# A change to a kernel

A Trainium2 kernel in raw Bass for eight cores. Each change is traced through the code before it is run; then its result is given, and at the end why.

## The inputs

From the reference program:

~~~python
D_MODEL = 2048
BATCH = 1
SEQ = 256
DEPTH = 1
CHUNK = 64
MEM_LEN = 256
Q_BLOCK = 128
TOKEN_BLOCK = 128
EPS = 1e-6
ROPE_THETA = 10000.0
A_WIDTH = D_MODEL // 2
A_HEADS = 8
A_HEAD_DIM = A_WIDTH // A_HEADS
IDX_HEADS = 16
IDX_DIM = 64
TOP_K_MAX = 256
POOL_WIDTH = D_MODEL // 4
POOL_WINDOWS = (2, 4, 8, 16)
POOL_GROUP = POOL_WIDTH // 4
M_WIDTH = D_MODEL // 4
M_HEADS = 4
M_HEAD_DIM = M_WIDTH // M_HEADS
IN_SPLITS = (A_WIDTH, A_WIDTH, A_WIDTH, IDX_HEADS * IDX_DIM, IDX_DIM, IDX_HEADS, POOL_WIDTH, M_WIDTH)
IN_WIDTH = 3 * A_WIDTH + IDX_HEADS * IDX_DIM + IDX_DIM + IDX_HEADS + POOL_WIDTH + M_WIDTH
MIX_WIDTH = A_WIDTH + POOL_WIDTH + M_WIDTH
PEER_HEADS = 8
N_KEYS = 128
N_EXPERTS = N_KEYS * N_KEYS
PEER_TOPK = 16
PEER_KEY_DIM = 256
kernel_name = 'hybrid_dsa_pool_mem_peer_block'
_drawn_inputs = setup_inputs
def setup_inputs(seed: int = 0) -> dict:
    key = jax.random.key(seed)
    ks = jax.random.split(key, 20)
    f32 = jnp.float32
    def nrm(k, shape, scale):
        return jax.random.normal(k, shape, f32) * scale
    def gain(k, shape):
        return 1.0 + 0.02 * jax.random.normal(k, shape, f32)
    L = DEPTH
    return {
        'x': jax.random.normal(ks[0], (BATCH, SEQ, D_MODEL), f32),
        'mem': jax.random.normal(ks[1], (BATCH, MEM_LEN, D_MODEL), f32),
        'attn_norm_gain': gain(ks[2], (L, D_MODEL)),
        'w_in': nrm(ks[3], (L, D_MODEL, IN_WIDTH), D_MODEL ** -0.5),
        'q_norm_gain': gain(ks[4], (L, A_HEAD_DIM)),
        'k_norm_gain': gain(ks[5], (L, A_HEAD_DIM)),
        'pool_w': nrm(ks[6], (L, len(POOL_WINDOWS), POOL_GROUP, POOL_GROUP), POOL_GROUP ** -0.5),
        'pool_scale': gain(ks[7], (L, POOL_WIDTH)),
        'mem_norm_gain': gain(ks[8], (L, D_MODEL)),
        'w_mem_kv': nrm(ks[9], (L, D_MODEL, 2 * M_WIDTH), D_MODEL ** -0.5),
        'mq_norm_gain': gain(ks[10], (L, M_HEAD_DIM)),
        'mk_norm_gain': gain(ks[11], (L, M_HEAD_DIM)),
        'w_out': nrm(ks[12], (L, MIX_WIDTH, D_MODEL), MIX_WIDTH ** -0.5),
        'ffn_norm_gain': gain(ks[13], (L, D_MODEL)),
        'peer_w_q': nrm(ks[14], (L, D_MODEL, PEER_HEADS * PEER_KEY_DIM), D_MODEL ** -0.5),
        'peer_sub_keys_1': nrm(ks[15], (L, N_KEYS, PEER_KEY_DIM // 2), (PEER_KEY_DIM // 2) ** -0.5),
        'peer_sub_keys_2': nrm(ks[16], (L, N_KEYS, PEER_KEY_DIM // 2), (PEER_KEY_DIM // 2) ** -0.5),
        'peer_u': nrm(ks[17], (L, N_EXPERTS, D_MODEL), D_MODEL ** -0.5),
        'peer_v': nrm(ks[18], (L, N_EXPERTS, D_MODEL), 0.5),
    }
def setup_inputs(seed=0):
    import zlib
    import numpy as np
    out = dict(_drawn_inputs(seed))
    spreads = {}
    factors = {'q_norm_gain': 14.053,
     'k_norm_gain': 11.666,
     'mem_norm_gain': 6.411,
     'mq_norm_gain': 6.713,
     'mk_norm_gain': 7.367,
     'pool_scale': 8.0,
     'ffn_norm_gain': 5.012}
    for name, (base, spread) in spreads.items():
        noise = np.random.default_rng([zlib.crc32(name.encode()), seed]).standard_normal(out[name].shape)
        drawn = base * np.exp(spread * noise) if base else spread * noise
        out[name] = jnp.asarray(drawn.astype(out[name].dtype))
    for name, factor in factors.items():
        out[name] = (out[name] * factor).astype(out[name].dtype)
    return out
~~~

## The kernel

This version passes the check below. Parts that the changes do not touch are left out, as marked.

~~~python
from contextlib import ExitStack
import concourse.bass as bass
from concourse import mybir
import numpy as np
F32 = mybir.dt.float32
F32R = mybir.dt.float32r
U32 = mybir.dt.uint32
ALU = mybir.AluOpType
ACT = mybir.ActivationFunctionType
AX_X = mybir.AxisListType.X
CORES = 8
P = 128
D = 2048
S = 256
T = S // CORES
J = P // T
SB = S // P
KT = D // P
C = D // J
EPS = 1e-6
A_HEADS, M_HEADS, IDX_HEADS, DH = 8, 4, 16, 128
POOL_WINDOWS = (2, 4, 8, 16)
PEER_HEADS, N_KEYS, TOPK = 8, 128, 16
N_EXPERTS = N_KEYS * N_KEYS
GROUPS = PEER_HEADS // J
PICKS = GROUPS * TOPK
SHARED = (8, 4)
NOWHERE = 65536.0
SEL_W = T + J * T
HALO = max(POOL_WINDOWS)
OWN = HALO + T
KI_W = 64 + IDX_HEADS
ATT_TOPK = 64
ATT_SCALE = 128.0 ** -0.5
IDX_SCALE = 64.0 ** -0.5
NOT_ADMISSIBLE = -1e38
TAKEN = -3e38
MASKED = -1e30
EARLY = [("ident", P), ("gain_a", KT), ("pad_early", 48)]
SEL = [("sel", SEL_W)]
LATE = [("gain_m", KT), ("adm", S // 64), ("rope_k", SB * 2 * 64), ("rope_q", 2 * 64),
        ("iota", TOPK), ("pool_w", J * P), ("keys", 2 * N_KEYS), ("pad_late", 28)]
SPREAD = [("head_gain", 4 * DH), ("pool_scale", P), ("resid", C)]
WIDTH = dict(EARLY + SEL + LATE + SPREAD)
FIRST, N_EARLY, N_CONST = {}, 0, 0
# ... lines 46 to 48 left out
N_EARLY = FIRST["sel"]
N_LATE, N_SPREAD = FIRST["sel"] + SEL_W, FIRST["head_gain"]
UNITS = []
# ... lines 52 to 57 left out
N_WEIGHTS = len(UNITS)
UNITS += [(f"{_x}{_g}", _i) for _x in "uv" for _g in range(GROUPS) for _i in range(TOPK)]
AT = {u: n for n, u in enumerate(UNITS)}
IS_U = [u[0] in ("u0", "u1") for u in UNITS]
PE_COUNT = [sum(not x for x in IS_U[:n + 1]) for n in range(len(UNITS))]
U_COUNT = [sum(IS_U[:n + 1]) for n in range(len(UNITS))]
UNIT = 2048
SLOTS = 10
EXTRA_BEFORE = {AT["km", 1]: ["ownT", "kz", "kT"], AT["km", 2]: ["x_rows0", "x_rows1"],
                AT["vm", 0]: ["mem_rows0", "mem_rows1"]}
EXTRA = [x for n in sorted(EXTRA_BEFORE) for x in EXTRA_BEFORE[n]]
SLOT_OF, FREED, LOADS = [], [], []
NOT_GATHERED = [SLOTS + EXTRA.index(x) for x in ("mem_rows0", "mem_rows1")]
# ... lines 71 to 86 left out
def build(nc, a, out):
    with ExitStack() as ctx:
        def sb(name, shape, dt=F32):
            return ctx.enter_context(nc.sbuf_tensor(name, shape, dt))[tuple(slice(None) for _ in shape)]
        def sem(name):
            return ctx.enter_context(nc.semaphore(name))
# ... lines 93 to 95 left out
        with ExitStack() as split:
            def sb_split(name, shape):
                return split.enter_context(nc.sbuf_tensor(name, shape, F32R))[tuple(slice(None) for _ in shape)]
# ... lines 99 to 110 left out
        w_ki = sb("w_ki", [P, KT, KI_W])
        ownT = sb("ownT", [P, KT, SEL_W])
        spare_b = region_b[:, KT * P:]
        spare_k = kT[:, A_HEADS // 2:, :].rearrange("p h s -> p (h s)")
        def const(name):
            return cst[:, FIRST[name]:FIRST[name] + WIDTH[name]]
        ident, gain_a, gain_m, adm = const("ident"), const("gain_a"), const("gain_m"), const("adm")
# ... lines 118 to 179 left out
        h_res = spare_b[:, 1536:2048]
# ... lines 181 to 186 left out
            def take(n):
                at[0] += n
                return r[:, at[0] - n:at[0]]
# ... lines 190 to 214 left out
        def cols(g):
            return slice(TOPK * (GROUPS - 1 - g), TOPK * (GROUPS - g))
        def shares(g):
            return slice(SHARED[0] * g, SHARED[0] * g + SHARED[g])
# ... lines 219 to 225 left out
        result = own1
        acc = ctx.enter_context(nc.psum_tensor("acc", [P, 4 * 512], F32))
        bank = [acc[:, i * 512:(i + 1) * 512] for i in range(4)]
        bank += [ctx.enter_context(nc.psum_tensor(f"bank{i}", [P, 512], F32))[:, :] for i in range(4, 8)]
# ... lines 230 to 235 left out
        gathered = [None if i in NOT_GATHERED else sem(f"gathered{i}") for i in range(SLOTS + len(EXTRA))]
        pe_used, u_used = sem("pe_used"), sem("u_used")
        ssq_done, var_done, std_done, rstd_done = sem("ssq_done"), sem("var_done"), sem("std_done"), sem("rstd_done")
        masks_done, sel_done = sem("masks_done"), sem("sel_done")
# ... lines 240 to 242 left out
        mt_psum, mt_evac = sem("mt_psum"), sem("mt_evac")
        own_in, wi_psum, wi_evac = sem("own_in"), sem("wi_psum"), sem("wi_evac")
        o_ssq_done, o_var_done, o_std = sem("o_ssq_done"), sem("o_var_done"), sem("o_std")
        ki_psum, ki_evac, ki_roped, ki_t, kiT_evac = (sem(x) for x in ("ki_psum", "ki_evac", "ki_roped", "ki_t", "kiT_evac"))
        wi_spread = sem("wi_spread")
        own1_evac, qi_roped, qi_t, qiT_evac = sem("own1_evac"), sem("qi_roped"), sem("qi_t"), sem("qiT_evac")
# ... lines 249 to 251 left out
        k_t, kT_evac = sem("k_t"), sem("kT_evac")
        logit_psum, logit_shift, prob_exp, sums_ready = (sem(x) for x in ("logit_psum", "logit_shift", "prob_exp", "sums_ready"))
        prob_t, probT_evac, ctx_psum, ctx_evac = sem("prob_t"), sem("probT_evac"), sem("ctx_psum"), sem("ctx_evac")
        qm_ssq_done = sem("qm_ssq_done")
        own2_evac, qm_var, qm_std, qm_ready = sem("own2_evac"), sem("qm_var"), sem("qm_std"), sem("qm_ready")
        own2_t, own2T_evac, pool_psum = sem("own2_t"), sem("own2T_evac"), sem("pool_psum")
        km_ssq_done, km_var, km_std, km_ready = (sem(x) for x in ("km_ssq_done", "km_var", "km_std", "km_ready"))
        km_t, kmT_evac = sem("km_t"), sem("kmT_evac")
        mprob_exp = sem("mprob_exp")
        mprob_t, mprobT_evac, ctxm_psum, ctxm_evac = sem("mprob_t"), sem("mprobT_evac"), sem("ctxm_psum"), sem("ctxm_evac")
        mix_ready, mix_pool, mix_t, mixT_evac = sem("mix_ready"), sem("mix_pool"), sem("mix_t"), sem("mixT_evac")
        h_done, h_ssq_done, h_sum, h_var_done, h_std, hn_done = (sem(x) for x in ("h_done", "h_ssq_done", "h_sum", "h_var_done", "h_std", "hn_done"))
        hn_t, hnT_evac, hrep_psum = sem("hn_t"), sem("hnT_evac"), sem("hrep_psum")
        pq_evac, pq_t, pqT_evac, pkey_psum, pkey_evac = (sem(x) for x in ("pq_evac", "pq_t", "pqT_evac", "pkey_psum", "pkey_evac"))
        experts_ready, pick_shift, pick_exp = sem("experts_ready"), sem("pick_shift"), sem("pick_exp")
        gelu_done, act_ready = sem("gelu_done"), sem("act_ready")
        numbers_done, list_psum, list_evac, v_marked = (sem(x) for x in ("numbers_done", "list_psum", "list_evac", "v_marked"))
        to_token_ready, to_token_used, shared_psum = (sem(x) for x in ("to_token_ready", "to_token_used", "shared_psum"))
        result_done, out_done = sem("result_done"), sem("out_done")
        dve_step = sem("dve_step")
        block = ctx.enter_context(nc.Block())
        place = [ring[:, i, :] for i in range(SLOTS)] + [{
            "ownT": ownT.rearrange("p k n -> p (k n)")[:, 0:UNIT], "kT": kT.rearrange("p h s -> p (h s)"),
            "kz": kz.rearrange("p b d -> p (b d)"),
            "x_rows0": x_rows[:, 0, :], "x_rows1": x_rows[:, 1, :],
            "mem_rows0": mem_rows[:, 0, :], "mem_rows1": mem_rows[:, 1, :]}[x] for x in EXTRA]
        last_use = {"ownT": (pe_used, PE_COUNT[AT["o2", 7]]), "kz": (k_t, 4), "kT": (logit_psum, 1), "x_rows0": (ctx_psum, 8),
                    "x_rows1": (ctx_psum, 8), "mem_rows0": (ctxm_psum, 4), "mem_rows1": (ctxm_psum, 4)}
        def slot(n):
            return place[SLOT_OF[n]]
        def slot_free(engine, n):
            m = FREED[n]
            if m in last_use:
                engine.wait_ge(*last_use[m])
            elif m is not None and IS_U[m]:
                engine.wait_ge(u_used, U_COUNT[m])
            elif m is not None:
                engine.wait_ge(pe_used, PE_COUNT[m])
        def unit_there(engine, n):
            filled = slot_in if n < N_WEIGHTS else gathered
            engine.wait_ge(filled[SLOT_OF[n]], 16 * LOADS[n])
        def quad(j):
            return slice(j * T, (j + 1) * T)
        @block.sync
        def _(sp):
            sp.dma_start(cst[:, 0:N_EARLY], a["c_early"]).then_inc(const_in, 16)
            for b in range(SB):
                sp.dma_start(x_rows[:, b, :], a["x"][b * P:(b + 1) * P, :]).then_inc(x_in[b], 16)
            for n in range(N_WEIGHTS):
                slot_free(sp, n)
                sp.dma_start(slot(n), a["w"][n]).then_inc(slot_in[SLOT_OF[n]], 16)
                if n == 0:
                    sp.dma_start(x_own, a["x_own"]).then_inc(own_in, 16)
                    sp.dma_start(sel, a["sel"]).then_inc(own_in, 16)
                if n == 2:
                    sp.dma_start(w_ki[:, :, :], a["w_ki"].rearrange("p (k n) -> p k n", k=KT)).then_inc(w_ki_in, 16)
                    sp.dma_start(cst[:, N_LATE:N_SPREAD], a["c_late"]).then_inc(late_in, 16)
                    sp.dma_start(head_gain_rows, a["head_gain"]).then_inc(rows_in, 16)
                    sp.dma_start(qr[0:J, :, :], a["pool_scale"].rearrange("j (g d) -> j g d", g=2)).then_inc(rows_in, 16)
                if n == AT["wo", 4]:
                    sp.wait_ge(score_psum, 1)
                    sp.wait_ge(qm_ssq_done, 1)
                    sp.dma_start(late_rows[:, 0:C + P], a["gain_f"]).then_inc(rows_in, 16)
                if n in (5, 6):
                    b = n - 5
                    if b == 0:
                        sp.wait_ge(o_ssq_done, 1)
                        sp.wait_ge(ssq_done, SB)
                    else:
                        sp.wait_ge(own_psum, 6)
                    sp.dma_start(mem_rows[:, b, :], a["mem"][b * P:(b + 1) * P, :]).then_inc(mem_in[b], 16)
            sp.wait_ge(result_done, 1)
            sp.dma_start(out, result[:, :]).then_inc(out_done, 16)
            sp.wait_ge(out_done, 16)
        @block.gpsimd
        def _(pool):
            pool.wait_ge(h_done, 1)
            pool.iota(numbers, [[1, P]], base=0, channel_multiplier=0, allow_small_or_imprecise_dtypes=True)
            pool.iota(place_of, [[P, PICKS]], base=0, channel_multiplier=1, allow_small_or_imprecise_dtypes=True).then_inc(numbers_done, 1)
            for g in range(GROUPS):
                pool.wait_ge(experts_ready, g + 1)
                for k in range(TOPK):
                    n = AT[f"u{g}", k]
                    slot_free(pool, n)
                    pool.indirect_dma_start(
                        out=slot(n), out_offset=None, in_=a["u"],
                        in_offset=bass.IndirectOffsetOnAxis(ap=routed[g]["e"][:, k:k + 1], axis=0),
                    ).then_inc(gathered[SLOT_OF[n]], 16)
            pool.wait_ge(v_marked, 1)
            for g in range(GROUPS):
                for k in range(TOPK):
                    n = AT[f"v{g}", k]
                    at = cols(g).start + k
                    slot_free(pool, n)
                    pool.indirect_dma_start(
                        out=slot(n), out_offset=None, in_=a["v"],
                        in_offset=bass.IndirectOffsetOnAxis(ap=v_expert[:, at:at + 1], axis=0),
                        bounds_check=N_EXPERTS - 1, oob_is_err=False,
                    ).then_inc(gathered[SLOT_OF[n]], 16)
        @block.tensor
        def _(pe):
            mm, tr = nc.tensor.matmul, nc.tensor.transpose
            def used(ins):
                ins.then_inc(pe_used, 1)
            def transpose_x():
                for m in range(8):
                    b, k0 = m // 4, 4 * (m % 4)
                    if m % 4 == 0:
                        pe.wait_ge(x_in[b], 16)
                    if m >= 4:
                        pe.wait_ge(xt_evac, m - 3)
                    for i in range(4):
                        ins = tr(bank[4 + m % 4][:, i * P:(i + 1) * P], x_rows[:, b, (k0 + i) * P:(k0 + i + 1) * P], ident)
                    ins.then_inc(xt_psum, 1)
            def transpose_mem(batches):
                for m in batches:
                    b, k0 = m % 2, 4 * (m // 2)
                    if m < 2:
                        pe.wait_ge(mem_in[b], 16)
                    else:
                        pe.wait_ge(mt_evac, m - 1)
                    for i in range(4):
                        ins = tr(bank[6 + m % 2][:, i * P:(i + 1) * P], mem_rows[:, b, (k0 + i) * P:(k0 + i + 1) * P], ident)
                    ins.then_inc(mt_psum, 1)
            def keys_unit(i):
                for kt in (2 * i, 2 * i + 1):
                    pe.wait_ge(w_lo_done, kt + 1)
                    for b in range(SB):
                        rows = slice(b * P, (b + 1) * P)
                        for x, w in ((XT_hi, w_hi), (XT_hi, w_lo), (XT_lo, w_hi)):
                            for half in range(2):
                                ins = mm(bank[2 * b + half], x[:, kt, rows], w[:, kt % 2, half * 512:(half + 1) * 512],
                                         start=kt == 0 and x is XT_hi and w is w_hi, stop=kt == KT - 1 and x is XT_lo)
                    if kt % 2 == 0:
                        ins.then_inc(keys_used, 1)
                used(ins)
            def own1_unit(kt):
                n = AT["o1", kt]
                unit_there(pe, n)
                for j in range(J):
                    ins = mm(bank[4][quad(j), :], ownT[:, kt, 0:T], slot(n)[:, j * 512:(j + 1) * 512],
                             start=kt == 0, stop=kt == KT - 1)
                used(ins)
            def own2_unit(i):
                n = AT["o2", i]
                if i == 0:
                    pe.wait_ge(own1_evac, 1)
                    pe.wait_ge(wi_evac, 1)
                unit_there(pe, n)
                w = slot(n).rearrange("p (k j n) -> p k j n", k=2, j=J)
                for kk in range(2):
                    kt = 2 * i + kk
                    for j in range(J):
                        mm(bank[4][quad(j), 0:P], ownT[:, kt, 0:T], w[:, kk, j, 0:P], start=kt == 0, stop=kt == KT - 1)
                    for j in range(J):
                        ins = mm(bank[5][quad(j), 0:P], ownT[:, kt, T * (j + 1):T * (j + 2)], w[:, kk, j, P:2 * P],
                                 start=kt == 0, stop=kt == KT - 1)
                used(ins)
            def mem_keys_unit(i):
                n = AT["km", i]
                if i == 0:
                    pe.wait_ge(k_evac, 4)
                    pe.wait_ge(mt_evac, 8)
                unit_there(pe, n)
                w = slot(n).rearrange("p (k n) -> p k n", k=4)
                for kk in range(4):
                    kt = 4 * i + kk
                    for b in range(SB):
                        ins = mm(bank[b], memT[:, kt, b * P:(b + 1) * P], w[:, kk, :], start=kt == 0, stop=kt == KT - 1)
                used(ins)
            pe.wait_ge(const_in, 16)
            transpose_x()
            pe.wait_ge(xt_evac, 8)
            pe.wait_ge(own_in, 32)
            for j in range(J):
                ins = mm(bank[4][quad(j), :], sel[:, 0:T], x_own[:, j * C:(j + 1) * C], start=True, stop=True)
            ins.then_inc(resid_psum, 1)
            keys_unit(0)
            pe.wait_ge(sel_done, 1)
            for m in range(6):
                if m >= 2:
                    pe.wait_ge(own_evac, m - 1)
                for i, k in enumerate(range(3 * m, min(3 * m + 3, KT))):
                    ins = mm(bank[6 + m % 2][:, i * SEL_W:(i + 1) * SEL_W], x_own[:, k * P:(k + 1) * P], sel_r, start=True, stop=True)
                ins.then_inc(own_psum, 1)
            pe.wait_ge(wki_lo_done, 1)
            for k in range(KT):
                mm(bank[5][:, 0:S], w_ki_split[:, k, :], XT_hi[:, k, :], start=k == 0, stop=False)
                ins = mm(bank[5][:, 0:S], w_ki_split[:, k, :], XT_lo[:, k, :], start=False, stop=k == KT - 1)
            ins.then_inc(ki_psum, 1)
            pe.wait_ge(own_evac, 6)
# ... lines 443 to 445 left out
            for i in range(1, 8):
                keys_unit(i)
                own1_unit(2 * i)
                own1_unit(2 * i + 1)
                if i == 1:
                    pe.wait_ge(ki_evac, 1)
                    for b in range(SB):
                        ins = mm(bank[5][:, S + b * 64:S + (b + 1) * 64], score[:, b * P:(b + 1) * P], fold, start=True, stop=True)
                    ins.then_inc(ki_psum, 1)
                    pe.wait_ge(rows_in, 32)
                    mm(bank[6], spread, head_gain_rows, start=True, stop=True)
                    mm(bank[7][:, 0:P], spread, pool_scale_rows, start=True, stop=True).then_inc(gains_psum, 1)
                if i == 2:
                    pe.wait_ge(ki_roped, 1)
                    for b in range(SB):
                        ins = tr(bank[6][:, b * P:(b + 1) * P], kidup[:, b, :], ident)
                    ins.then_inc(ki_t, 1)
                if i >= 4:
                    pe.wait_ge(kiT_evac, 1)
                    transpose_mem(range(2 * i - 8, 2 * i - 6))
            pe.wait_ge(ki_evac, 2)
            for k in range(KT):
                for j in range(J):
                    ins = mm(bank[5][quad(j), 384:388], ownT[:, k, 0:T], w_ki[:, k, 64 + 4 * j:68 + 4 * j],
                             start=k == 0, stop=k == KT - 1)
            ins.then_inc(wi_psum, 1)
            for i in range(3):
                own2_unit(i)
            mem_keys_unit(0)
            pe.wait_ge(qi_roped, 1)
            pe.wait_ge(mt_evac, 8)
            for c in range(2):
                ins = tr(bank[6][:, c * P:(c + 1) * P], qir[:, c * P:(c + 1) * P], ident)
            ins.then_inc(qi_t, 1)
            own2_unit(3)
            pe.wait_ge(qiT_evac, 1)
            pe.wait_ge(kiT_evac, 1)
            for hh in range(2):
                for c in range(2):
                    ins = mm(bank[6 + hh][:, c * S:(c + 1) * S], qiT[64 * hh:64 * hh + 64, c, :], kiT[64 * hh:64 * hh + 64, :],
                             start=True, stop=True)
            ins.then_inc(idx_psum, 1)
            own2_unit(4)
            pe.wait_ge(idx_relu, 2)
# ... lines 490 to 495 left out
            for g in range(2):
                ins = tr(bank[7][:, g * P:(g + 1) * P], qr[:, g, :], ident)
            ins.then_inc(q_t, 1)
            pe.wait_ge(qT_evac, 1)
            for m in range(4):
# ... lines 501 to 504 left out
                for h in range(4):
                    ins = tr(bank[6 + m % 2][:, h * P:(h + 1) * P], kz[:, b, (h0 + h) * P:(h0 + h + 1) * P], ident)
                ins.then_inc(k_t, 1)
            pe.wait_ge(kT_evac, 4)
            for g in range(2):
                for j in range(J):
                    ins = mm(bank[6][quad(j), g * S:(g + 1) * S], qT[:, g, quad(j)], kT[:, 4 * g + j, :], start=True, stop=True)
            ins.then_inc(logit_psum, 1)
            for i in range(5, 8):
# ... lines 514 to 522 left out
            tr(bank[7][:, 0:P], qmz, ident)
            tr(bank[7][:, P:2 * P], dz, ident).then_inc(own2_t, 1)
            pe.wait_ge(probT_evac, 2)
            for m in range(8):
# ... lines 527 to 541 left out
            def values_unit(i):
                n = AT["v", i]
                unit_there(pe, n)
                pe.wait_ge(ctx_evac, i + 1)
                w = slot(n).rearrange("p (k n) -> p k n", k=2)
                for kk in range(2):
                    kt = 2 * i + kk
                    for g in range(2):
                        for j in range(J):
                            ins = mm(bank[2 + g][quad(j), 0:P], ctxT[:, kt, g * P + j * T:g * P + (j + 1) * T],
                                     w[:, kk, (4 * g + j) * P:(4 * g + j + 1) * P], start=kt == 0, stop=kt == KT - 1)
                used(ins)
# ... lines 554 to 601 left out
            pe.wait_ge(ctxm_evac, 4)
            mm(bank[7], late_spread, gain_f_rows, start=True, stop=True).then_inc(gains_psum, 1)
            for kt in range(KT):
                n = AT["wo", kt]
                if kt == 2:
                    pe.wait_ge(mix_ready, 3)
                    tr(bank[6][:, 0:P], mix[:, 3, :], ident).then_inc(mix_t, 1)
                if kt == 3 * J:
                    pe.wait_ge(mixT_evac, 2)
# ... lines 611 to 614 left out
            pe.wait_ge(h_ssq_done, 1)
            mm(bank[6][:, 0:1], tmask4[:, :, :].rearrange("p j t -> p (j t)"), h_ssq, start=True, stop=True).then_inc(h_sum, 1)
            pe.wait_ge(hn_done, 1)
            for c in range(J):
# ... lines 619 to 621 left out
            for g in range(GROUPS):
                for i in range(8):
                    n = AT[f"wq{g}", i]
                    unit_there(pe, n)
                    w = slot(n).rearrange("p (k n) -> p k n", k=2)
                    for kk in range(2):
                        kt = 2 * i + kk
                        for j in range(J):
                            ins = mm(bank[4][quad(j), 0:2 * P] if g == 0 else bank[6][quad(j), 0:2 * P],
                                     hnT[:, kt % J, T * (kt // J):T * (kt // J + 1)],
                                     w[:, kk, j * 2 * P:(j + 1) * 2 * P], start=kt == 0, stop=kt == KT - 1)
# ... lines 633 to 635 left out
                for w in range(2):
                    ins = tr(bank[7][:, w * P:(w + 1) * P], r["qz"][:, w * P:(w + 1) * P], ident)
                ins.then_inc(pq_t, 1)
                pe.wait_ge(pqT_evac, g + 1)
                for w in range(2):
                    ins = mm(bank[7][:, 2 * P + w * P:2 * P + (w + 1) * P], r["qT"][:, w, :], keys[:, w, :], start=True, stop=True)
                ins.then_inc(pkey_psum, 1)
                if g == 0:
                    for j in range(J):
                        if j == 0:
                            pe.wait_ge(masks_done, 1)
                        ins = mm(bank[j], rep[:, j, :, :].rearrange("p r t -> p (r t)"), hn, start=True, stop=True)
                    ins.then_inc(hrep_psum, 1)
                if g + 1 < GROUPS:
                    pe.wait_ge(pkey_evac, g + 1)
            pe.wait_ge(experts_ready, GROUPS)
            for m in range(8):
                if m >= 3:
                    pe.wait_ge(list_evac, m - 2)
                for i in range(4):
                    at = 4 * m + i
                    ins = tr(bank[(4, 6, 7)[m % 3]][:, i * P:(i + 1) * P], expert[:, at:at + 1].to_broadcast([P, P]), ident)
                ins.then_inc(list_psum, 1)
            pe.wait_ge(list_evac, 8)
            for s in range(SHARED[0]):
                pe.wait_ge(to_token_ready, s + 1)
                mm(bank[4], to_row[0][:, s, :], to_token[s % 2][:, 512:1024], start=s == 0, stop=s == SHARED[0] - 1)
                mm(bank[6], to_row[0][:, s, :], to_token[s % 2][:, 0:512], start=s == 0, stop=False).then_inc(to_token_used, 1)
            for g in range(GROUPS):
                pe.wait_ge(act_ready, g + 1)
                for k in range(TOPK):
                    n = AT[f"v{g}", k]
                    unit_there(pe, n)
                    for c in range(J):
                        ins = mm(bank[5][quad(c), :], spread_w[g][:, k, :], slot(n)[:, c * C:(c + 1) * C],
                                 start=g == 0 and k == 0, stop=g == GROUPS - 1 and k == TOPK - 1)
                    used(ins)
                    if g == 0 and k == 11:
                        for s in range(SHARED[1]):
                            pe.wait_ge(to_token_ready, SHARED[0] + s + 1)
                            ins = mm(bank[6], to_row[1][:, s, :], to_token[s // 2][:, s % 2 * 512:(s % 2 + 1) * 512],
                                     start=False, stop=s == SHARED[1] - 1)
                        ins.then_inc(shared_psum, 1)
        @block.scalar
        def _(act):
            def run(dst, src, function, **more):
                return nc.scalar.activation(dst, src, function, **more)
            def row_squares(rows, arrived, first, scratch):
                for b in range(SB):
                    act.wait_ge(arrived[b], 16)
                    if first + b:
                        act.wait_ge(ssq_done, first + b)
                    run(scratch, rows[:, b, :], ACT.Square, accum_out=ssq[:, first + b:first + b + 1]).then_inc(ssq_done, 1)
            def row_std(first):
                act.wait_ge(var_done, first // SB + 1)
                run(rstd[:, first:first + SB], var[:, first:first + SB], ACT.Sqrt).then_inc(std_done, 1)
            def split_keys_unit(i):
                n = AT["k", i]
                unit_there(act, n)
                for kk in range(2):
                    if i and kk == 0:
                        act.wait_ge(keys_used, i)
                    if i and kk == 1:
                        act.wait_ge(pe_used, PE_COUNT[AT["k", i - 1]])
                    run(w_hi[:, kk, :], slot(n)[:, kk * 1024:(kk + 1) * 1024], ACT.Copy).then_inc(w_hi_done, 1)
            def evac_mem(m):
                b, k0 = m % 2, 4 * (m // 2)
                act.wait_ge(mt_psum, m + 1)
                act.wait_ge(mt_evac, m)
                for i in range(4):
                    ins = run(memT[:, k0 + i, b * P:(b + 1) * P], bank[6 + m % 2][:, i * P:(i + 1) * P], ACT.Copy,
                              scale=gain_m[:, k0 + i:k0 + i + 1])
                ins.then_inc(mt_evac, 1)
            act.wait_ge(const_in, 16)
            run(table_junk[:, 0:1], ident[:, 0:1], ACT.Sqrt)
            for m in range(8):
                b, k0 = m // 4, 4 * (m % 4)
# ... lines 713 to 726 left out
            act.wait_ge(w_ki_in, 16)
            run(w_ki_split[:, :, 0:64], w_ki[:, :, 0:64], ACT.Copy).then_inc(wki_hi_done, 1)
            row_std(0)
            split_keys_unit(1)
            act.wait_ge(ki_psum, 1)
            run(score, bank[5][:, 0:S], ACT.Copy).then_inc(ki_evac, 1)
            split_keys_unit(2)
            act.wait_ge(ki_psum, 2)
            act.wait_ge(rstd_done, 1)
            for b in range(SB):
                ins = run(kiz[:, b, :], bank[5][:, S + b * 64:S + (b + 1) * 64], ACT.Copy, scale=rstd[:, b:b + 1])
            ins.then_inc(ki_evac, 1)
            split_keys_unit(3)
            act.wait_ge(ki_t, 1)
# ... lines 741 to 746 left out
            for i in range(4, 8):
                if i < 7:
                    split_keys_unit(i + 1)
                evac_mem(2 * i - 7)
            act.wait_ge(pe_used, PE_COUNT[AT["o1", KT - 1]])
            run(own1, bank[4], ACT.Copy).then_inc(own1_evac, 1)
            act.wait_ge(wi_psum, 1)
            run(wi, bank[5][:, 384:388], ACT.Copy, scale=IDX_HEADS ** -0.5).then_inc(wi_evac, 1)
            for b in range(SB):
# ... lines 756 to 776 left out
            for m in range(4):
                b, h0 = m // 2, 4 * (m % 2)
                act.wait_ge(k_t, m + 1)
                run(kT[:, h0:h0 + 4, b * P:(b + 1) * P], bank[6 + m % 2].rearrange("p (h s) -> p h s", h=4), ACT.Copy).then_inc(kT_evac, 1)
            act.wait_ge(pe_used, PE_COUNT[AT["o2", 7]])
            run(qmz, bank[4][:, 0:P], ACT.Copy).then_inc(own2_evac, 1)
            run(dz, bank[5][:, 0:P], ACT.Copy).then_inc(own2_evac, 1)
# ... lines 784 to 797 left out
            def sums_evac(m):
                act.wait_ge(ctx_psum, m + 1)
                act.wait_ge(ctx_evac, m)
                for i in range(2):
                    k = 2 * m + i
                    ins = run(ctxT[:, k, :], bank[6 + m % 2][:, i * S:(i + 1) * S], ACT.Copy, scale=gain_a[:, k:k + 1])
                ins.then_inc(ctx_evac, 1)
            for m in range(1, 8, 2):
                sums_evac(m)
            run(table_junk[:, 0:1], ident[:, 0:1], ACT.Sqrt)
            act.wait_ge(pe_used, PE_COUNT[AT["km", 3]])
            act.wait_ge(k_roped, 2)
            for b in range(SB):
# ... lines 811 to 818 left out
            for b in range(SB):
                act.wait_ge(km_t, b + 1)
                run(kmT[:, :, b * P:(b + 1) * P], bank[6 + b].rearrange("p (h s) -> p h s", h=4), ACT.Copy).then_inc(kmT_evac, 1)
            act.wait_ge(pe_used, PE_COUNT[AT["v", 7]])
            act.wait_ge(sums_ready, 1)
            for g in range(2):
# ... lines 825 to 832 left out
            for m in range(1, 4, 2):
# ... lines 834 to 838 left out
                ins.then_inc(ctxm_evac, 1)
            act.wait_ge(pe_used, PE_COUNT[AT["vm", 3]])
            act.wait_ge(sums_ready, 2)
            run(mix[:, 3, :], bank[4][:, 0:P], ACT.Copy, scale=m_inv).then_inc(mix_ready, 1)
            run(table_junk[:, 1:2], ident[:, 0:1], ACT.Sqrt)
            act.wait_ge(mix_t, 2)
            run(mixT[:, 3 * J:, :].rearrange("p k t -> p (k t)"), bank[6][:, 0:P], ACT.Copy).then_inc(mixT_evac, 1)
            act.wait_ge(h_done, 1)
            run(hn, h_res, ACT.Square, accum_out=h_ssq).then_inc(h_ssq_done, 1)
            act.wait_ge(h_var_done, 1)
            run(h_rstd, h_var, ACT.Sqrt).then_inc(h_std, 1)
            act.wait_ge(hn_t, 1)
            run(hnT, bank[7].rearrange("p (c t) -> p c t", c=J), ACT.Copy).then_inc(hnT_evac, 1)
            run(table_junk[:, 0:1], ident[:, 0:1], ACT.Exp)
            for g in range(GROUPS):
                r = routed[g]
                act.wait_ge(pe_used, PE_COUNT[AT[f"wq{g}", 7]])
                run(r["qz"], bank[4][:, 0:2 * P] if g == 0 else bank[6][:, 0:2 * P], ACT.Copy).then_inc(pq_evac, 1)
                act.wait_ge(pq_t, g + 1)
                run(r["qT"], bank[7][:, 0:2 * P].rearrange("p (w t) -> p w t", w=2), ACT.Copy).then_inc(pqT_evac, 1)
                act.wait_ge(pkey_psum, g + 1)
                run(r["score"], bank[7][:, 2 * P:4 * P].rearrange("p (w n) -> p w n", w=2), ACT.Copy).then_inc(pkey_evac, 1)
                act.wait_ge(pick_shift, g + 1)
                run(r["g"], r["g"], ACT.Exp, accum_out=r["sum"]).then_inc(pick_exp, 1)
            for m in range(8):
                act.wait_ge(list_psum, m + 1)
                run(listed[:, 512 * m:512 * (m + 1)], bank[(4, 6, 7)[m % 3]], ACT.Copy).then_inc(list_evac, 1)
            run(table_junk[:, 1:2], ident[:, 0:1], ACT.Gelu)
            for g in range(GROUPS):
                act.wait_ge(u_used, TOPK * (g + 1))
                run(routed[g]["act"], routed[g]["h"], ACT.Gelu).then_inc(gelu_done, 1)
        @block.vector
        def _(dve):
            steps = [0]
            tt, ts, stt, red = nc.vector.tensor_tensor, nc.vector.tensor_scalar, nc.vector.scalar_tensor_tensor, nc.vector.tensor_reduce
            def link(ins):
                steps[0] += 1
                ins.then_inc(dve_step, 1)
                dve.wait_ge(dve_step, steps[0])
            def variance(dst, sums, n):
                return ts(dst, sums, 1.0 / n, EPS, ALU.mult, ALU.add)
            def row_rstd(first):
                cols = slice(first, first + SB)
                dve.wait_ge(ssq_done, first + SB)
                variance(var[:, cols], ssq[:, cols], D).then_inc(var_done, 1)
                dve.wait_ge(std_done, first // SB + 1)
                nc.vector.reciprocal(rstd[:, cols], rstd[:, cols]).then_inc(rstd_done, 1)
                dve.wait_ge(rstd_done, first // SB + 1)
            def evac_mem(m):
                b, k0 = m % 2, 4 * (m // 2)
                dve.wait_ge(mt_psum, m + 1)
                if m:
                    dve.wait_ge(mt_evac, m)
                tt(memT[:, k0:k0 + 4, b * P:(b + 1) * P], bank[6 + m % 2].rearrange("p (k s) -> p k s", k=4),
                   gain_m[:, k0:k0 + 4].unsqueeze(2).to_broadcast([P, 4, P]), ALU.mult).then_inc(mt_evac, 1)
            def split_keys_unit(i):
                n = AT["k", i]
                for kk in range(2):
                    dve.wait_ge(w_hi_done, 2 * i + kk + 1)
                    tt(w_lo[:, kk, :], slot(n)[:, kk * 1024:(kk + 1) * 1024], w_hi[:, kk, :], ALU.subtract).then_inc(w_lo_done, 1)
            def rope(dst, z, cos, sin, heads, half, tA, tB):
                step_a = tt(tA, z, cos, ALU.mult)
                link(tt(tB, z, sin, ALU.mult))
                a3, b3, d3 = (v.rearrange("p (h g f) -> p h g f", g=2, f=half) for v in (tA_flat[0], tB_flat[0], dst))
                tt(d3[:, :, 0, :], a3[:, :, 0, :], b3[:, :, 1, :], ALU.subtract)
                return tt(d3[:, :, 1, :], a3[:, :, 1, :], b3[:, :, 0, :], ALU.add)
            tA_flat, tB_flat = [None], [None]
            dve.wait_ge(const_in, 16)
            tt(fold, ident[:, 0:64], ident[:, 64:128], ALU.add)
            ident_j = ident.rearrange("p (j t) -> p j t", j=J)
            link(red(tmask, ident.rearrange("p (j t) -> p t j", j=J), AX_X, ALU.add))
            nc.vector.tensor_copy(tmask4, tmask[:, :].unsqueeze(1).to_broadcast([P, J, T]))
            for m in range(8):
# ... lines 912 to 930 left out
            dve.wait_ge(wki_hi_done, 1)
            tt(w_ki_split[:, :, 64:128], w_ki[:, :, 0:64], w_ki_split[:, :, 0:64], ALU.subtract).then_inc(wki_lo_done, 1)
            split_keys_unit(1)
            split_keys_unit(2)
# ... lines 935 to 944 left out
            link(tt(gain_qk, head_gain[:, 2, :], head_gain[:, 3, :], ALU.mult))
            dve.wait_ge(ki_evac, 2)
            z4 = kiz[:, :, :].rearrange("p b (g f) -> p b g f", g=2)
            tA = tmp[:, 0, 0:P].rearrange("p (b g f) -> p b g f", b=SB, g=2)
# ... lines 949 to 970 left out
            tt(d4[:, :, 0, :], a4[:, :, 0, :], b4[:, :, 1, :], ALU.subtract)
            tt(d4[:, :, 1, :], a4[:, :, 1, :], b4[:, :, 0, :], ALU.add).then_inc(qi_roped, 1)
            dve.wait_ge(wi_evac, 1)
            tt(wi_s, tmask4[:, :, :].rearrange("p j t -> p (j t)").unsqueeze(1).to_broadcast([P, 4, P]),
# ... lines 975 to 987 left out
            tt(d4[:, :, 0, :], a4[:, :, 0, :], b4[:, :, 1, :], ALU.subtract)
            tt(d4[:, :, 1, :], a4[:, :, 1, :], b4[:, :, 0, :], ALU.add).then_inc(q_roped, 1)
            dve.wait_ge(k_ssq_done, SB)
            variance(k_ssq, k_ssq, DH).then_inc(k_var, 1)
# ... lines 992 to 994 left out
            for b in range(SB):
# ... lines 996 to 1003 left out
                tt(d4[:, :, 0, :], a4[:, :, 0, :], b4[:, :, 1, :], ALU.subtract)
                tt(d4[:, :, 1, :], a4[:, :, 1, :], b4[:, :, 0, :], ALU.add).then_inc(k_roped, 1)
            dve.wait_ge(score_psum, 1)
            link(tt(score[:, :].rearrange("p (c s) -> p c s", s=64), bank[2][:, 0:S].rearrange("p (c s) -> p c s", s=64),
# ... lines 1008 to 1025 left out
            def sums_evac(m):
                dve.wait_ge(ctx_psum, m + 1)
                if m:
                    dve.wait_ge(ctx_evac, m)
                tt(ctxT[:, 2 * m:2 * m + 2, :], bank[6 + m % 2].rearrange("p (k s) -> p k s", k=2),
                   gain_a[:, 2 * m:2 * m + 2].unsqueeze(2).to_broadcast([P, 2, S]), ALU.mult).then_inc(ctx_evac, 1)
# ... lines 1032 to 1056 left out
            dve.wait_ge(resid_evac, 1)
            dve.wait_ge(pe_used, PE_COUNT[AT["wo", KT - 1]])
            tt(h_res, resid, bank[5], ALU.add).then_inc(h_done, 1)
            dve.wait_ge(h_sum, 1)
            variance(h_var, bank[6][:, 0:1], D).then_inc(h_var_done, 1)
# ... lines 1062 to 1064 left out
            dve.wait_ge(gains_psum, 2)
            stt(hn, h_res, h_rstd, bank[7], ALU.mult, ALU.mult).then_inc(hn_done, 1)
            def best_eight(lists, half):
                cols = slice(8 * half, 8 * half + 8)
                for values, best, where in lists:
                    ins = nc.vector.max(best[:, cols], values)
                link(ins)
                for values, best, where in lists:
                    ins = nc.vector.max_index(where[:, cols], best[:, cols], values)
                link(ins)
                if half == 0:
                    for values, best, where in lists:
                        ins = nc.vector.match_replace(values, best[:, cols], values, TAKEN)
                    link(ins)
            def route(g):
# ... lines 1080 to 1096 left out
                stt(expert[:, cols(g)], r["i12"][:, 0, :], float(N_KEYS), r["i12"][:, 1, :], ALU.mult, ALU.add)
                stt(r["e"], r["i12"][:, 0, :], float(N_KEYS), r["i12"][:, 1, :], ALU.mult, ALU.add).then_inc(experts_ready, 1)
                ts(r["g"], r["pick"], r["pick"][:, 0:1], None, ALU.subtract).then_inc(pick_shift, 1)
            def dots(g, first, end):
                for k in range(first, end):
                    n = AT[f"u{g}", k]
                    unit_there(dve, n)
                    stt(slot(n), slot(n), 1.0, acc[:, :], ALU.mult, ALU.mult, accum_out=routed[g]["h"][:, k:k + 1]).then_inc(u_used, 1)
            def find_last(g):
                for half in range(2):
                    at = slice(cols(g).start + 8 * half, cols(g).start + 8 * half + 8)
                    ins = nc.vector.max_index(found[:, at], expert[:, at], listed[:, 0:P * cols(g).stop])
                link(ins)
            def mark_shared():
# ... lines 1111 to 1120 left out
                link(ins)
                stt(v_expert, skipped, NOWHERE, expert, ALU.mult, ALU.add).then_inc(v_marked, 1)
                ts(kept, skipped, -1.0, 1.0, ALU.mult, ALU.add)
                for g in range(GROUPS):
# ... lines 1125 to 1145 left out
            def weights(g):
                r = routed[g]
                dve.wait_ge(pick_exp, g + 1)
                link(nc.vector.reciprocal(r["inv"], r["sum"]))
                dve.wait_ge(gelu_done, g + 1)
                link(stt(r["w"], r["act"], r["inv"], r["g"], ALU.mult, ALU.mult))
                link(tt(at_value[g], at_share[g], r["w"].unsqueeze(1).to_broadcast([P, SHARED[g], TOPK]), ALU.mult))
                link(red(shared_w[:, shares(g)], at_value[g], AX_X, ALU.add))
                link(tt(r["w"], r["w"], kept[:, cols(g)], ALU.mult))
                tt(spread_w[g], tmask[:, :].unsqueeze(1).to_broadcast([P, TOPK, T]), r["w"].unsqueeze(2).to_broadcast([P, TOPK, T]), ALU.mult)
                link(tt(to_row[g], to_row[g], shared_w[:, shares(g)].unsqueeze(2).to_broadcast([P, SHARED[g], P]), ALU.mult))
            def spread_share(g, s):
                n = to_tile[g].shape[2]
                at = to_token[s % 2] if g == 0 else to_token[s // 2][:, s % 2 * 512:(s % 2 + 1) * 512]
                if g == 0 and s >= 2:
                    dve.wait_ge(to_token_used, s - 1)
                if g == 1 and s % 2 == 0:
                    dve.wait_ge(to_token_used, SHARED[0])
                tt(at.rearrange("p (k t) -> p k t", k=n), to_tile[g][:, s, :].unsqueeze(2).to_broadcast([P, n, T]),
                   tmask[:, :].unsqueeze(1).to_broadcast([P, n, T]), ALU.mult).then_inc(to_token_ready, 1)
            def add_shared(g):
                if g == 0:
                    dve.wait_ge(to_token_used, SHARED[0])
                else:
                    dve.wait_ge(shared_psum, 1)
                tt(spread_w[g], spread_w[g], bank[4 if g == 0 else 6].rearrange("p (k t) -> p k t", k=TOPK), ALU.add).then_inc(act_ready, 1)
            route(0)
            dve.wait_ge(hrep_psum, 1)
# ... lines 1174 to 1177 left out
            find_last(1)
            dots(0, 8, 10)
            dve.wait_ge(list_evac, 8)
            find_last(0)
            dots(0, 10, 12)
            mark_shared()
            dots(0, 12, TOPK)
            weights(0)
            for s in range(SHARED[0]):
                spread_share(0, s)
                dots(1, s, s + 1)
            add_shared(0)
            dots(1, SHARED[0], TOPK)
            weights(1)
            for s in range(SHARED[1]):
                spread_share(1, s)
            add_shared(1)
            dve.wait_ge(pe_used, PE_COUNT[AT["v1", TOPK - 1]])
            tt(result, h_res, bank[5], ALU.add).then_inc(result_done, 1)
def constants():
    pos = np.arange(S, dtype=np.float32)
    def rope(half):
        inv = (np.float32(10000.0) ** (-np.arange(half, dtype=np.float32) / np.float32(half))).astype(np.float32)
        ang = (pos[:, None] * inv[None, :]).astype(np.float32)
        return np.stack([np.cos(ang), np.sin(ang)], axis=1).astype(np.float32)
    pool = np.zeros((J, S, S), np.float32)
    for g, w in enumerate(POOL_WINDOWS):
        for t in range(S):
            lo = max(t + 1 - w, 0)
            pool[g, lo:t + 1, t] = np.float32(1.0) / np.float32(t + 1 - lo)
            pool[g, t, t] -= 1.0
    eye = np.eye(S, dtype=np.float32)
    rope_a = rope(64)
    def by_rows(x):
        return x.reshape(SB, P, -1).transpose(1, 0, 2).reshape(P, -1)
    cores = []
    for c in range(CORES):
        own = slice(c * T, (c + 1) * T)
        sel = np.concatenate([eye[:, own]] + [pool[g][:, own] for g in range(J)], axis=1)
        sel = np.concatenate([np.zeros((HALO, SEL_W), np.float32), sel])[c * T:c * T + OWN]
        adm = np.where(np.arange(S // 64) <= c * T // 64, 0.0, NOT_ADMISSIBLE).astype(np.float32)
        cores.append({
            "ident": np.eye(P, dtype=np.float32), "sel": sel, "adm": np.tile(adm, (P, 1)),
            "rope_k": by_rows(rope_a), "rope_q": np.tile(rope_a[own].reshape(T, -1), (J, 1)),
            "pad_early": np.zeros((P, 48), np.float32), "pad_late": np.zeros((P, 28), np.float32),
            "iota": np.tile(np.arange(TOPK, dtype=np.float32), (P, 1)),
        })
    return cores
def weight_units(w_in, w_mem, w_out, w_q):
    q, k, v, qi, ki, wi, pu, qm = np.split(w_in, np.cumsum([1024, 1024, 1024, 1024, 64, 16, 512])[:7], axis=1)
    def tiles(w):
        return w.reshape(KT, P, -1)
    def blocks(w, n):
        return tiles(w).reshape(KT, P, J, n)
    q4 = tiles(q).reshape(KT, P, 2, J, DH).transpose(0, 1, 3, 2, 4).reshape(KT, P, J, 2 * DH)
    o1 = np.concatenate([q4, blocks(qi, 256)], axis=3).reshape(KT, P, UNIT)
    o2 = np.concatenate([blocks(qm, DH), blocks(pu, DH)], axis=3).reshape(KT, P, 1024)
    def pack(t):
        n = UNIT // t.shape[2]
        return t.reshape(KT // n, n, P, -1).transpose(0, 2, 1, 3).reshape(KT // n, P, UNIT)
    parts = {"k": pack(tiles(k)), "o1": o1, "o2": pack(o2), "km": pack(tiles(w_mem[:, :512])), "vm": pack(tiles(w_mem[:, 512:])),
             "v": pack(tiles(v)), "wo": tiles(w_out), "wq0": pack(tiles(w_q[:, :1024])), "wq1": pack(tiles(w_q[:, 1024:]))}
    w_ki = np.concatenate([ki, wi], axis=1).reshape(KT, P, KI_W).transpose(1, 0, 2).reshape(P, KT * KI_W)
    return np.stack([parts[name][i] for name, i in UNITS[:N_WEIGHTS]]), w_ki
def kernel(**inputs):
# ... lines 1243 to 1245 left out
    w, w_ki = weight_units(x["w_in"][0], x["w_mem_kv"][0], x["w_out"][0], x["peer_w_q"][0])
    rows = x["x"][0]
    def by_k(g):
        return g.reshape(KT, P).T
    spread = np.repeat(np.eye(J, dtype=np.float32), T, axis=1)
    rows_of = {
        "head_gain": np.tile(np.concatenate([x[g][0] for g in ("q_norm_gain", "k_norm_gain", "mq_norm_gain", "mk_norm_gain")]), (J, 1)),
# ... lines 1253 to 1272 left out
    aps = {n: nc.dram_tensor(f"in_{n}", v.shape, F32, kind="ExternalInput").ap() for n, v in maps[0].items()}
    out = nc.dram_tensor("out_h", (P, C), F32, kind="ExternalOutput").ap()
# ... lines 1275 to 1279 left out
~~~

## The check

Each version is built for the chip and then run in the instruction-level simulator with its race detector on. The run must end, and the outputs must be finite and agree with the reference within bounds. A version can fail by a data race, a semaphore race, a deadlock, NaN or inf, wrong values, a read of memory that it has not written, or a refusal by the build. The simulator fills memory that was never written with NaN and refuses most reads of bytes that still belong to an earlier tile. The race detector takes semaphore waits and drains, with what follows from them, as order. Queue order serves between TensorE's matmuls and transposes, except in the row-tile case below; on another engine it does not order a compute instruction's write after an earlier compute instruction's read, whatever the distance. It also counts as data races, when nothing orders them, two engines on one PSUM bank and 32-partition quadrant, reads included; two matmuls from different row tiles of one tiling mode into one bank and quadrant; and two Pool instructions in which different Q7 cores both read or both write the same 16 partitions, the cores being counted from each operand's start partition. A wait on an engine's compute instruction covers its earlier compute instructions. Most reads of SBUF or PSUM bytes last written under another tensor's name are refused, padding included.

## Change 1, to the kernel above

~~~diff
--- before.py
+++ after.py
@@ -267,7 +267,7 @@
         gelu_done, act_ready = sem("gelu_done"), sem("act_ready")
         numbers_done, list_psum, list_evac, v_marked = (sem(x) for x in ("numbers_done", "list_psum", "list_evac", "v_marked"))
         to_token_ready, to_token_used, shared_psum = (sem(x) for x in ("to_token_ready", "to_token_used", "shared_psum"))
-        result_done, out_done = sem("result_done"), sem("out_done")
+        result_done, result_half_done, out_done = sem("result_done"), sem("result_half_done"), sem("out_done")
         dve_step = sem("dve_step")
         block = ctx.enter_context(nc.Block())
         place = [ring[:, i, :] for i in range(SLOTS)] + [{
@@ -321,8 +321,8 @@
                         sp.wait_ge(own_psum, 6)
                     sp.dma_start(mem_rows[:, b, :], a["mem"][b * P:(b + 1) * P, :]).then_inc(mem_in[b], 16)
             sp.wait_ge(result_done, 1)
-            sp.dma_start(out, result[:, :]).then_inc(out_done, 16)
-            sp.wait_ge(out_done, 16)
+            sp.dma_start(out[:, 0:C // 2], result[:, 0:C // 2]).then_inc(out_done, 16)
+            sp.wait_ge(out_done, 32)
         @block.gpsimd
         def _(pool):
             pool.wait_ge(h_done, 1)
@@ -661,6 +661,7 @@
                 pe.wait_ge(to_token_ready, s + 1)
                 mm(bank[4], to_row[0][:, s, :], to_token[s % 2][:, 512:1024], start=s == 0, stop=s == SHARED[0] - 1)
                 mm(bank[6], to_row[0][:, s, :], to_token[s % 2][:, 0:512], start=s == 0, stop=False).then_inc(to_token_used, 1)
+            mm(bank[5], ident, h_res, start=True, stop=False)
             for g in range(GROUPS):
                 pe.wait_ge(act_ready, g + 1)
                 for k in range(TOPK):
@@ -668,7 +669,7 @@
                     unit_there(pe, n)
                     for c in range(J):
                         ins = mm(bank[5][quad(c), :], spread_w[g][:, k, :], slot(n)[:, c * C:(c + 1) * C],
-                                 start=g == 0 and k == 0, stop=g == GROUPS - 1 and k == TOPK - 1)
+                                 start=False, stop=g == GROUPS - 1 and k == TOPK - 1)
                     used(ins)
                     if g == 0 and k == 11:
                         for s in range(SHARED[1]):
@@ -867,6 +868,10 @@
             for g in range(GROUPS):
                 act.wait_ge(u_used, TOPK * (g + 1))
                 run(routed[g]["act"], routed[g]["h"], ACT.Gelu).then_inc(gelu_done, 1)
+            act.wait_ge(pe_used, PE_COUNT[AT["v1", TOPK - 1]])
+            run(result[:, C // 2:], bank[5][:, C // 2:], ACT.Copy).then_inc(result_half_done, 1)
+            act.wait_ge(result_half_done, 1)
+            act.dma_start(out[:, C // 2:], result[:, C // 2:]).then_inc(out_done, 16)
         @block.vector
         def _(dve):
             steps = [0]
@@ -1193,7 +1198,7 @@
                 spread_share(1, s)
             add_shared(1)
             dve.wait_ge(pe_used, PE_COUNT[AT["v1", TOPK - 1]])
-            tt(result, h_res, bank[5], ALU.add).then_inc(result_done, 1)
+            nc.vector.tensor_copy(result[:, 0:C // 2], bank[5][:, 0:C // 2]).then_inc(result_done, 1)
 def constants():
     pos = np.arange(S, dtype=np.float32)
     def rope(half):
~~~

### Trace

1. The hunks in order.
 - Semaphores: `result_half_done` is added beside `result_done` and `out_done`.
 - Sync queue: the store covers only `out[:, 0:C // 2]` from `result[:, 0:C // 2]`; the last wait becomes `out_done` >= 32.
 - Tensor queue: `mm(bank[5], ident, h_res, start=True, stop=False)` is added after the group-0 shared loop. It touches PSUM bank 5, all 128 partitions, 512 columns.
 - Tensor queue: the expert-sum matmuls into `bank[5][quad(c), :]` take `start=False` throughout.
 - Scalar queue: a wait on `pe_used`, an activation Copy from `bank[5][:, C // 2:]` to `result[:, C // 2:]`, a wait on `result_half_done`, and a DMA of that half to `out`.
 - Vector queue: the last `tt` becomes a `tensor_copy` of `bank[5][:, 0:C // 2]` into `result[:, 0:C // 2]`.

2. Sizes. D = 2048 and J = 128 // 32 = 4, so C = 512 and C // 2 = 256. `result = own1` receives `bank[4]` whole earlier in `run(own1, bank[4], ACT.Copy)`, so it is [128, 512]. The halves are columns 0:256 and 256:512, with no overlap or gap in `result` or in `out`, whose shape is `(P, C)`. Bounds close.

3. `out_done`: who increments and who waits? The sync store gives 16 and the scalar store gives 16; the only wait is `sp.wait_ge(out_done, 32)`. No increment beyond 32 exists, and no intermediate value is waited for, so the DMA semaphore warning in the Trainium skill's DMA page, that two DMAs on one semaphore mislead a partial wait, does not bite. Only the full sum is waited on. A deadlock would need one of the two stores never to be issued. The scalar one needs `pe_used` at its final count and `result_half_done` 1 from the Copy just before it. Neither depends on sync. This closes.

4. `result_half_done`: one increment, by the activation, and one wait for 1 on the same queue before `act.dma_start`. The store therefore reads landed bytes. The sync store waits `result_done` 1 from the vector copy and reads only the left half, which that copy writes. Both stores are ordered after their producers. A DMA issued from the scalar engine is an ordinary hardware-generated one.

5. The added matmul. Does it run before `h_res` exists or while bank 5 is still read? `tt(h_res, resid, bank[5], ALU.add).then_inc(h_done, 1)` is both the last earlier reader of bank 5 and the writer of `h_res`. Scalar waits `h_done` 1 before its Square, which increments `h_ssq_done`; the tensor queue waits `h_ssq_done` 1 long before. So both the read of bank 5 and the write of `h_res` come first. Between there and the new matmul the printed tensor work uses banks 0 to 3 (`hrep`), 4 or 6 (`wq`), 7, and (4, 6, 7) for the lists. Bank 5 is idle. Lines 619 to 621 and 633 to 635 are left out and not guessed at.

6. Is `h_res` still intact there? It is `spare_b[:, 1536:2048]`, and the old final line `tt(result, h_res, bank[5], ALU.add)` read it after every expert product, later than the new read. A writer in between would have spoiled that old sum. `ident` is used by the list transposes immediately ahead of the new line, so it is present too. Shapes: stationary [128, 128], moving [128, 512], output one 2 KiB bank, within the one-bank limit. The allocation of `region_b` is left out, so its declared dtype cannot be read.

7. Accumulation. The first v matmul used to have start set, with k = 0, g = 0, separately in each quadrant. Now `start=True` on the full 128 partitions clears and sets the bits of bank 5 in all four quadrants over all 512 columns, leaving `ident.T @ h_res = h_res`. First trip g = 0, k = 0: c = 0..3 adds into partitions 0:32, 32:64, 64:96, 96:128. Middle trip g = 0, k = 11: four adds, then the shared products go to bank 6 only. Last trip g = 1, k = 15: four adds with stop. By the Trainium skill's PSUM page, a matmul without the first flag adds where the bit is set, so bank 5 ends as `h_res` plus the expert sum. Dropping the vector add is then right arithmetically. All these matmuls contract over 128 partitions from partition 0, so no pair comes from different row tiles.

8. Does `pe_used` count shift? The new matmul does not call `used`, so `PE_COUNT[AT["v1", TOPK - 1]]` is still the final count. Both new readers reach it only after the last `used(ins)` for k = 15.

9. Who orders the write of `result` by scalar against older readers of `own1`? The final `pe_used` follows `act_ready` 2, incremented by vector in `add_shared(1)`; vector's earlier instructions are covered. The bytes the scalar store reads are written under the name `own1` by the Copy. This closes.

10. The two reads of bank 5. Scalar:
 `act.wait_ge(pe_used, PE_COUNT[AT["v1", TOPK - 1]])`, then `run(result[:, C // 2:], bank[5][:, C // 2:], ACT.Copy)`.
 Vector:
 `dve.wait_ge(pe_used, PE_COUNT[AT["v1", TOPK - 1]])`, then `nc.vector.tensor_copy(result[:, 0:C // 2], bank[5][:, 0:C // 2])`.
 Both wait the same value and no other. Is there any edge between them? Scalar signals `result_half_done`, awaited only by scalar. Vector signals `result_done`, awaited only by sync. Scalar's last signal to vector is `gelu_done`, awaited in `weights(1)` and so given before either read; vector's last signal toward scalar runs through `act_ready` and the tensor engine, again before both. Nothing orders the pair.

11. Do the disjoint columns help? The reads cover bytes 0:1024 and 1024:2048 of each partition's bank 5, on all 128 partitions, so all four quadrants are shared. The Trainium skill's PSUM page says a collision goes by bank and quadrant, not by address, and that a scalar read against a vector read raises it at disjoint columns too. The check counts the same pair as a data race, reads included. Step 10 therefore ends in a finding: two unordered engine reads of bank 5 in quadrants 0 to 3.

12. Remaining places. The Copy after Gelu needs no new operand kind, and both PSUM reads are legal for their engines. A `tensor_copy` of [128, 256] float32 matches its destination. The added semaphore is one name. No fault found here.

13. Weighing. Addition through PSUM, the store halves and the semaphore counts hold. The fault is the pair of bank 5 reads at the tail, released by the same `pe_used` value with no edge on any schedule. The detector judges order rather than timing, so it should report this whichever engine runs first. No certain earlier failure shows in the printed lines; the remaining doubt is the unseen declaration of `region_b`. The forecast is a data race by PSUM bank conflict between scalar and vector.

Verdict before the run: it fails with a data race (chance of passing: 3 in 100).

### Result

The version failed with a data race.

~~~text
PsumBankConflict: PSUM bank conflict (core 0): Activation READ(bank5) and the earlier DVE READ(bank5) both use PSUM bank 5, partitions 0-31, and nothing orders them: the earlier instruction is DVE instruction #299 and engine Activation is only synchronized with DVE instructions through #298.
Prior Instruction I-2896 : DVE TensorCopy wait:S[pe_used]>=112 out=[dt.float32@own1_set:[[512, 128], [1, 256]]] in=[dt.float32@bank5_set:[[512, 128], [1, 256]]]  update:S[result_done]++1
Current Instruction I-2353 : ACT Activation wait:S[pe_used]>=112 out=[dt.float32@own1_set+256:[[512, 128], [1, 256]]] in=[dt.float32@bank5_set+256:[[512, 128], [1, 256]], 0, 1, 0] func=ActivationFunctionType.Copy  update:S[result_half_done]++1
~~~

## Trying a fix

Steps 10 and 11 found this: Activation I-2353 and DVE I-2896 both wait only for pe_used 112, and ACT is synchronized only through DVE #298, not copy #299. The repair tried here orders the bank 5 reads; ACT waiting for result_done 1 does so.

~~~diff
--- before.py
+++ after.py
@@ -870,4 +870,5 @@
                 run(routed[g]["act"], routed[g]["h"], ACT.Gelu).then_inc(gelu_done, 1)
             act.wait_ge(pe_used, PE_COUNT[AT["v1", TOPK - 1]])
+            act.wait_ge(result_done, 1)
             run(result[:, C // 2:], bank[5][:, C // 2:], ACT.Copy).then_inc(result_half_done, 1)
             act.wait_ge(result_half_done, 1)
~~~

The vector copy's own completion increment now precedes the scalar read, so every shared quadrant of bank 5 is ordered. Vector's last wait needs only the tensor engine's count, so no cycle forms. result_done still rises once and may serve two waiters; out_done still totals 32. The remaining risk is a wrong value in the PSUM-seeded sum, which the race could have hidden; the printed flags and operands support that sum, so this weighs little. Chance of passing: 94 in 100.

The patched version passed the check.

The pass confirms that the wait orders the two tail reads of bank 5 and that the sum seeded with `h_res` meets the bounds; the patched version was not run on a chip. The patch cures the fault and keeps the seed and both stores. It gives up the overlap of the two reads. A split by partition halves would put them in different quadrants, but no run tested it.

## Why change 1 failed

The rule is in the check's text and the Trainium skill's PSUM page: two engines may not use one PSUM bank and quadrant unordered, reads against reads included, even at disjoint columns. Before the change vector alone read bank 5 at the tail, behind `pe_used`. That page says that such reads, when they overlap, raise an error on the chip and mostly return wrong data, so a chip would be exposed.

The trace in hindsight. Steps 10 and 11 decided it, and both hold. Step 6 is false in "`ident` is used by the list transposes immediately ahead of the new line": after those transposes come `pe.wait_ge(list_evac, 8)` and the `SHARED[0]` loop, 8 trips of 2 matmuls, 16 in all, none reading `ident`. Its conclusion that `ident` is loaded stands. Step 3's "Neither depends on sync" is too strong, since `pe_used` counts units whose weights sync loads. Sync issues all those loads before its last waits, so there is still no deadlock. Step 6 left the dtype of `region_b` unseen; the failing run reached a simulator report, so the build had not refused it. The seeding argument of step 7 was not settled by the failing run, which stopped at the race. The patched version keeps the seed and passed, which bears it out within the check's bounds.

To carry over. When two engines access one PSUM bank and 32-partition quadrant, as in an evacuation split by columns between ScalarE and VectorE, check that something orders the two accesses, directly or through another engine. Reads count too, and disjoint columns do not separate them.
